# A change to a kernel

A Trainium2 kernel in Tile. Each change is traced through the code before it is run; then its result is given, and at the end why.

## The inputs

From the reference program:

~~~python
D_MODEL = 1024
BATCH = 1
SEQ = 256
DEPTH = 1
D_MIX = D_MODEL
HEAD_DIM = 64
NSA_HEADS = 8
NSA_KV_HEADS = 2
NSA_WIDTH = NSA_HEADS * HEAD_DIM
KV_W = NSA_KV_HEADS * HEAD_DIM
CONV_GROUPS = 8
CONV_WIDTH = D_MIX - NSA_WIDTH
CONV_K = 3
CMP_BLK = 32
CMP_STRIDE = 16
SEL_BLK = 64
SEL_TOPN = 8
WINDOW = 512
Q_BLK = 64
FORCE_SCORE = 1e4
REL_BUCKETS = 32
REL_MAX_DIST = 128
PEER_HEADS = 8
PEER_NKEYS = 128
PEER_EXPERTS = PEER_NKEYS * PEER_NKEYS
PEER_QDIM = 128
PEER_TOPK = 16
PEER_CHUNK = 128
EPS = 1e-6
IN_SIZES = (NSA_WIDTH, KV_W, KV_W, KV_W, KV_W, KV_W, KV_W, NSA_HEADS * 3,
            CONV_WIDTH, CONV_WIDTH, CONV_WIDTH)
IN_COLS = sum(IN_SIZES)
SPLIT_POINTS = tuple(int(v) for v in np.cumsum(IN_SIZES)[:-1])
kernel_name = 'hybrid_nsa_shortconv_peer'
_drawn_inputs = setup_inputs
def setup_inputs(seed: int = 0) -> dict:
    key = jax.random.key(seed)
    ks = jax.random.split(key, 24)
    L, D, dh = DEPTH, D_MODEL, HEAD_DIM
    def nrm(k, shape, s):
        return jax.random.normal(k, shape, jnp.float32) * s
    def gain(k, shape):
        return 1.0 + 0.05 * jax.random.normal(k, shape, jnp.float32)
    return {
        'x': nrm(ks[0], (BATCH, SEQ, D), 1.0),
        'c': nrm(ks[1], (BATCH, D), 1.0),
        'ln_mix_g': gain(ks[2], (L, D)),
        'ln_ffn_g': gain(ks[3], (L, D)),
        'w_mod': nrm(ks[4], (L, D, 6 * D), 0.5 * D ** -0.5),
        'b_mod': nrm(ks[5], (L, 6 * D), 0.02),
        'w_in': nrm(ks[6], (L, D, IN_COLS), D ** -0.5),
        'cmp_pe_k': nrm(ks[7], (L, CMP_BLK, dh), 0.1),
        'cmp_pe_v': nrm(ks[8], (L, CMP_BLK, dh), 0.1),
        'cmp_wk1': nrm(ks[9], (L, CMP_BLK * dh, dh), (CMP_BLK * dh) ** -0.5),
        'cmp_wk2': nrm(ks[10], (L, dh, dh), dh ** -0.5),
        'cmp_wv1': nrm(ks[11], (L, CMP_BLK * dh, dh), (CMP_BLK * dh) ** -0.5),
        'cmp_wv2': nrm(ks[12], (L, dh, dh), dh ** -0.5),
        'conv_w': nrm(ks[13], (L, CONV_K, 1, CONV_WIDTH), CONV_K ** -0.5),
        'norm_attn_g': gain(ks[14], (L, NSA_WIDTH)),
        'norm_conv_g': gain(ks[15], (L, CONV_WIDTH)),
        'w_out': nrm(ks[16], (L, D_MIX, D), D_MIX ** -0.5),
        'peer_wq': nrm(ks[17], (L, D, PEER_HEADS * PEER_QDIM), D ** -0.5),
        'peer_keys': nrm(ks[18], (L, PEER_HEADS, 2, PEER_NKEYS, PEER_QDIM // 2), (PEER_QDIM // 2) ** -0.5),
        'peer_u': nrm(ks[19], (L, PEER_EXPERTS, D), D ** -0.5),
        'peer_v': nrm(ks[20], (L, PEER_EXPERTS, D), PEER_HEADS ** -0.5),
        'rel_table': nrm(ks[21], (REL_BUCKETS, NSA_HEADS), 0.5),
        'ln_final_g': gain(ks[22], (D,)),
    }
def setup_inputs(seed=0):
    import zlib
    import numpy as np
    out = dict(_drawn_inputs(seed))
    spreads = {}
    factors = {'ln_ffn_g': 4.015,
     'cmp_pe_k': 8.0,
     'cmp_pe_v': 3.886,
     'norm_attn_g': 4.927,
     'norm_conv_g': 4.572}
    for name, (base, spread) in spreads.items():
        noise = np.random.default_rng([zlib.crc32(name.encode()), seed]).standard_normal(out[name].shape)
        drawn = base * np.exp(spread * noise) if base else spread * noise
        out[name] = __import__('jax').numpy.asarray(drawn.astype(out[name].dtype))
    for name, factor in factors.items():
        out[name] = (out[name] * factor).astype(out[name].dtype)
    return out
~~~

## The kernel

This version passes the check below. Parts that the changes do not touch are left out, as marked.

~~~python
import math
from contextlib import ExitStack
from itertools import chain, zip_longest
import numpy as np
import concourse.bass as bass
import concourse.tile as tile
from concourse import mybir
from concourse.masks import make_identity
F32 = mybir.dt.float32
F32R = mybir.dt.float32r
F16 = mybir.dt.float16
I32 = mybir.dt.int32
U32 = mybir.dt.uint32
AF = mybir.ActivationFunctionType
OP = mybir.AluOpType
AX = mybir.AxisListType.X
PSUM = bass.MemoryType.PSUM
DRAM = bass.MemoryType.DRAM
T = 256
D = 1024
KT_ = 8
INTER = (0, 4, 1, 5, 2, 6, 3, 7)
H = 8
NE = 128
XA = 28
XG = 62
XL = 92
NL = NE - 3
LISTS = ((0, 64, 36, 13, 48), (64, NL, 35, 12, 47))
XM = 100
# ... lines 31 to 44 left out
def layer(nc, tc, d, dbg=None):
    V, S, G, E, Q = nc.vector, nc.scalar, nc.gpsimd, nc.tensor, nc.sync
    es = ExitStack()
    def pool(name, bufs=1, space=None, stack=es, side=None):
        kw = {"space": space} if space is not None else {}
        if side:
            kw["side"] = side
        return stack.enter_context(tc.tile_pool(name=name, bufs=bufs, **kw))
    def show(name, ap):
        if dbg and name in dbg:
            Q.dma_start(dbg[name], ap)
    def mm(out, lhsT, rhs, start, stop):
        E.matmul(out, lhsT, rhs, start=start, stop=stop)
# ... lines 58 to 61 left out
    lists, room_v = {}, []
    def gather(out, rows, ix):
        G.indirect_dma_start(out=out, out_offset=None, in_=rows, in_offset=bass.IndirectOffsetOnAxis(ap=ix, axis=0))
    def weights(src, n=D):
        if isinstance(src, int):
            raw = room_v.pop(0)()
            gather(raw, vrows, lists["v"][:, src:src + 1])
        else:
            raw = wst.tile([128, n], F32, name="wraw", bufs=4)
            Q.dma_start(raw, src)
        return raw
    def mod_tile(j, k):
        return d["w_mod"][k * 128:(k + 1) * 128, j * D:(j + 1) * D]
    lanes = {}
    def in_order(ins):
        eng = ins.ins.engine
        if lanes is not None:
            if eng in lanes:
                lanes.pop(eng).close()
            lanes[eng] = ExitStack()
            lanes[eng].enter_context(tc.issue_after(ins.ins))
    def split(raw, name="w", p=wst, bufs=3, low=V):
        n = raw.shape[1]
        hi = p.tile([128, n], F32R, name=name + "hi", tag=name + "hi", bufs=bufs)
        lo = p.tile([128, n], F32R, name=name + "lo", bufs=bufs)
        if act_busy[0]:
            act_busy[0] -= 1
            V.tensor_copy(hi, raw)
        else:
            in_order(S.copy(hi, raw))
        in_order(low.tensor_sub(lo, raw, hi.bitcast(F32)))
# ... lines 93 to 95 left out
    def put(src, n=D, low=V, use=None, room=lambda: True):
        order.append((src, n, use or (lambda raw: ready.append(split(raw, low=low))), room))
    def put_out(k):
        put(d["w_out"][k], D, use=lambda raw: outs.append(split(raw, "wo", f, 5)), room=lambda: len(outs) < 5)
    def load():
        while order:
            src, n, use, room = order[0]
            col = isinstance(src, int) and taken.index(src) % 7 < 3
            if sum(c == col for *_, c in raws) >= (3 if col else RAW):
                break
            order.pop(0)
            raws.append((weights(src, n), use, room, col))
    def ahead(n=3):
        load()
        while raws and len(ready) < n and raws[0][2]():
            raw, use, *_ = raws.pop(0)
            use(raw)
            load()
    def next_weights():
        ahead()
        return ready.pop(0)
    for i in (4, 5, 0, 1, 2, 3):
        put(win[i])
    for k in range(0, KT_, 2):
        put(wv[:, k * 280:(k + 2) * 280], 560)
    for i in (6, 7):
        put(win[i])
    for c in range(4):
        for i in (16, 12, 8):
            put(win[i + c], low=G if (3 * c + (16 - i) // 4) % 2 else V)
        if c > 1:
            for k in (2 * c, 2 * c + 1):
                put_out(k)
    put_out(0)
    for k in range(1, 4):
        put(d["w_out"][k])
    for h in range(H):
# ... lines 133 to 140 stand in the diff
    for e0, _, n0, m0, m1 in LISTS:
        both, alone = list(range(e0 + m0, e0 + n0)), list(range(e0, e0 + m0)) + list(range(e0 + n0, e0 + m1))
        taken += both[:2] + [q for two in zip_longest(both[2:], alone) for q in two if q is not None]
    for q in taken:
        put(q)
    hs = ExitStack()
    hp_ = pool("hT", stack=hs, side="right")
# ... lines 148 to 155 left out
    xn = f.tile([128, 2, D], F32, name="x")
    for a in range(2):
        Q.dma_start(xn[:, a], d["x"][a * 128:(a + 1) * 128])
# ... lines 159 to 163 left out
    S.preload_act_table_set("natural_log_exp_and_others")
# ... lines 165 to 168 left out
    def rstd_steps(out, sums, n, name, rest=None, p=None):
        w = sums.shape[1]
        t = (p or aw).tile([128, 4, w], F32, name=name, bufs=1)
        V.tensor_scalar(t[:, 0], sums, 1.0 / n, EPS if rest is None else rest, op0=OP.mult, op1=OP.add)
        S.activation(t[:, 1], t[:, 0], AF.Ln)
        S.activation(t[:, 2], t[:, 1], AF.Exp, scale=-0.5)
# ... lines 175 to 185 left out
    def rstd(*args):
        for _ in rstd_steps(*args):
            pass
    cact = const.tile([128, KT_], F32, name="cact")
    ct = f.tile([128, KT_], F32, name="ct")
    S.activation(ct, vec[:, V_C:V_C + 8], AF.Exp, scale=-1.0)
    V.tensor_scalar(ct, ct, 1.0, None, op0=OP.add)
    V.reciprocal(ct, ct)
    V.tensor_mul(cact, vec[:, V_C:V_C + 8], ct)
    def gather_mod(acc, w, k):
        if k == 0:
            return V.tensor_scalar(acc, w, cact[:, 0:1], None, op0=OP.mult)
        else:
            return V.scalar_tensor_tensor(acc, w, cact[:, k:k + 1], acc, op0=OP.mult, op1=OP.add)
# ... lines 200 to 205 left out
    def mod_vec(j, acc, vb):
        o = const.tile([128, KT_], F32, name="mod%d" % j)
        V.tensor_add(o, mod_cols(acc, 0, KT_, "scc", 1), vec[:, vb:vb + KT_])
        return o
    def row_bias(row, out, queue=Q):
        queue.dma_start(out, bass.AP(tensor=d["rows"].tensor, offset=d["rows"].offset + row * D, ap=[[0, 128], [1, D]]))
    def mod_rows(acc, out, bias, psp, tag):
        for n in range(2):
            p = psp.tile([128, 512], F32, name=tag, bufs=2)
            mm(p, ones, acc[:, n * 512:(n + 1) * 512], True, True)
            V.tensor_add(out[:, n * 512:(n + 1) * 512], p, bias[:, n * 512:(n + 1) * 512])
    def macc():
        return f.tile([128, D], F32, name="macc", bufs=4)
    ms1 = f.tile([128, 2], F32, name="ms1")
    r1 = f.tile([128, 2], F32, name="r1")
# ... lines 221 to 223 left out
    rstd(r1, ms1, D, "rs1")
    xT = f.tile([128, KT_, T], F32, name="xT", tag="xT")
    for a in range(2):
        S.activation(xs[a], xn[:, a], AF.Copy, scale=r1[:, a:a + 1])
    for k in range(0, KT_, 2):
# ... lines 229 to 237 left out
    mm(p, rels.rearrange("p r h -> p (r h)"), oneh, True, True)
# ... lines 239 to 243 left out
    for k in range(KT_):
        gather_mod(acc, weights(mod_tile(1, k)), k)
    A1 = const.tile([128, KT_], F32, name="A1")
    sh1 = const.tile([128, KT_], F32, name="sh1")
    pA = mod_cols(acc, 0, KT_)
    acc = macc()
    for k in range(KT_ - 1):
        gather_mod(acc, weights(mod_tile(0, k)), k)
        if k == 4:
            V.tensor_add(A1, pA, vec[:, V_SC1:V_SC1 + KT_])
            V.scalar_tensor_tensor(A1, A1, 1.0, vec[:, V_G1:V_G1 + 8], op0=OP.add, op1=OP.mult)
    w = weights(mod_tile(0, KT_ - 1))
    for k0, k1 in ((0, 2), (2, KT_)):
        cs = slice(k0 * 128, k1 * 128)
        V.scalar_tensor_tensor(acc[:, cs], w[:, cs], cact[:, KT_ - 1:KT_], acc[:, cs], op0=OP.mult, op1=OP.add)
    ahead(1)
    hT = [hp_.tile([128, KT_, T], F32R, name=n) for n in ("hhi", "hlo")]
    for k0, k1 in ((0, 2), (2, KT_)):
        V.tensor_add(sh1[:, k0:k1], mod_cols(acc, k0, k1), vec[:, V_SH1 + k0:V_SH1 + k1])
        for k in range(k0, k1, 2):
            t = aw.tile([128, 2, T], F32, name="ht", tag="pts", bufs=2)
            for i in range(2):
                S.activation(hT[0][:, k + i], xT[:, k + i], AF.Identity, scale=A1[:, k + i:k + i + 1],
                             bias=sh1[:, k + i:k + i + 1])
            V.tensor_scalar(t[:, 0], xT[:, k], A1[:, k:k + 1], sh1[:, k:k + 1], op0=OP.mult, op1=OP.add)
            S.activation(t[:, 1], xT[:, k + 1], AF.Identity, scale=A1[:, k + 1:k + 2], bias=sh1[:, k + 1:k + 2])
            for i in range(2):
                V.tensor_sub(hT[1][:, k + i], t[:, i], hT[0][:, k + i].bitcast(F32))
    def prod3(out, whi, wlo, k_w, k_h, first, last, n=T, off=0):
        hh, hl = hT[0][:, k_h, off:off + n], hT[1][:, k_h, off:off + n]
        mm(out, whi[:, k_w * 128:(k_w + 1) * 128], hh, first, False)
        mm(out, whi[:, k_w * 128:(k_w + 1) * 128], hl, False, False)
        mm(out, wlo[:, k_w * 128:(k_w + 1) * 128], hh, False, last)
    accs = {j: macc() for j in (2, 3, 4)}
    def side_mods():
        tiles = [(j, k) for j in (2, 3, 4) for k in range(KT_)]
        def load(n):
            if n < len(tiles):
                w = f.tile([128, D], F32, name="mraw", bufs=2)
                Q.dma_start(w, mod_tile(*tiles[n]))
                loaded.append(w)
# ... lines 285 to 288 left out
        for n, (j, k) in enumerate(tiles):
            if n:
                load(n + 1)
            w = loaded.pop(0)
            if n < 8 or k == 0:
                in_order(gather_mod(accs[j], w, k))
            else:
                in_order(S.activation(w, w, AF.Copy, scale=cact[:, k:k + 1]))
                G.tensor_add(accs[j], accs[j], w)
# ... lines 298 to 300 left out
    def more_side(n):
        while nside[0] < n:
            next(side, None)
            nside[0] += 1
    def project():
        whi, wlo = next_weights()
        p = ps.tile([128, T], F32, name="pj", bufs=2)
        for k in range(KT_):
            prod3(p, whi, wlo, k, k, k == 0, k == KT_ - 1)
# ... lines 310 to 318 left out
    for s in range(2):
        Y = f.tile([128, 4, 144], F32, name="Y%d" % s)
        G.memset(Y, 0.0)
        p = project()
        Q.dma_start(Y[:, 2, 0:16], d["pe"][:, s])
# ... lines 324 to 327 left out
        Ys.append(Y)
        if s == 0:
            for i in range(2):
                Q.dma_start(cw1[i], d["cw1"][:, i])
            Q.dma_start(cw2, d["cw2"])
    def compress(s):
        hp = ps.tile([64, 3, 16], F32, name="pt", bufs=2)
        for j in range(16):
            ya = Ys[s][:, 0:3, j:j + 128].rearrange("p g (n e) -> p g n e", e=8)[:, :, :, 0]
            mm(hp, cw1[s][:, j, :], ya, j == 0, j == 15)
# ... lines 338 to 371 left out
    def keys(b):
# ... lines 373 to 377 left out
        for _ in zip_longest(*gens):
# ... lines 379 to 410 left out
    V.tensor_scalar(gate, gate, 1.0, None, op0=OP.add)
    V.reciprocal(gate, gate)
    rowi = f.tile([128, 1], F32, name="rowi")
    G.iota(rowi, pattern=[[0, 1]], base=0, channel_multiplier=1, allow_small_or_imprecise_dtypes=True)
    V.tensor_scalar(rowi, rowi, 31.0, None, op0=OP.is_ge)
# ... lines 416 to 423 left out
    class Unit:
# ... lines 425 to 428 left out
        def scores(self, g):
# ... lines 430 to 439 left out
            self.heads.append((sc, aw.tile([128, 2, T], F32, name="Sb", bufs=3)))
# ... lines 441 to 516 left out
    def add_out(p, r, a, cs):
# ... lines 518 to 520 left out
        V.tensor_add(xn[:, a, cs], xn[:, a, cs], t)
    def conv():
        bias = aw.tile([128, D], F32, name="mbias", tag="junk", bufs=1)
# ... lines 524 to 529 left out
        for c in range(4):
# ... lines 531 to 548 left out
            S.activation(mc[0][:, c], oc, AF.Copy, scale=gc)
# ... lines 550 to 558 left out
            if c == 3:
# ... lines 560 to 562 left out
                for a in range(2):
                    mm(p[:, a:a + 1], sums[:, a * 128:(a + 1) * 128], ones[:, 0:1], True, True)
# ... lines 565 to 567 left out
        for a in range(2):
            for n in range(2):
                cs = slice(n * 512, n * 512 + 512)
                p = ps.tile([128, 512], F32, name="pj", bufs=2)
                out_products(p, mc, outs, a, cs, range(4))
                yield
                add_out(p, rc, a, cs)
# ... lines 575 to 579 left out
    next(fill)
    for u, unit in enumerate(units):
        after = units[u + 1] if u + 1 < len(units) else None
        before = units[u - 1] if u else None
# ... lines 584 to 595 left out
        next(fill, None)
# ... lines 597 to 599 left out
        next(fill, None)
# ... lines 601 to 604 left out
        next(fill, None)
# ... lines 606 to 608 left out
        next(fill, None)
# ... lines 610 to 612 left out
    for _ in fill:
        pass
# ... lines 615 to 619 left out
    w = outs[4:] + [ready.pop(0) for _ in range(3)]
    parts = [(ps.tile([128, 512], F32, name="sc" if a else "pj", bufs=2), a, slice(n * 512, n * 512 + 512))
             for a in range(2) for n in range(2)]
    def part(i, ks):
        p, a, cs = parts[i]
        out_products(p, ma, w, a, cs, ks)
    ms2 = f.tile([128, 2, 8], F32, name="ms2")
    def attn_out(i, at, c0=0, c1=512):
        p, a, cs = parts[i]
        cs = slice(cs.start + c0, cs.start + c1)
        t = aw.tile([128, 512], F32, name="cot", bufs=2)[:, :c1 - c0]
        V.scalar_tensor_tensor(t, p[:, c0:c1], ra[:, a:a + 1], gt1[:, cs], op0=OP.mult, op1=OP.mult)
        yield
        V.tensor_add(xn[:, a, cs], xn[:, a, cs], t)
        yield
        j = aw.tile([128, 512], F32, name="j2", tag="junk", bufs=1)
        S.activation(j[:, :c1 - c0], xn[:, a, cs], AF.Square, accum_out=ms2[:, a, at:at + 1])
        yield
    def gather_squares(a, i):
        V.tensor_scalar(ms2[:, a, 4 + i:5 + i], ms2[:, a, i:i + 1], 1.0 / D, ms2[:, a, 3 + i:4 + i] if i else EPS,
                        op0=OP.mult, op1=OP.add)
    def diagonal(a, i, out):
        yield from rstd_steps(ms2[:, a, 7:8], ms2[:, a, i:i + 1], D, "rs2%d" % a, ms2[:, a, 3 + i:4 + i])
        V.tensor_scalar(out, ident, ms2[:, a, 7:8], None, op0=OP.mult)
    def norm_turned(a, dg):
        out = {}
        n = 2 if a else 4
        for j in range(0, 4, n):
            for i in (0, 4):
                p = ps.tile([128, n, 128], F32, name=("sc" if i else "pj") if a else "pt", bufs=2)
                for k in range(n):
                    mm(p[:, k], xn[:, a, (i + j + k) * 128:(i + j + k + 1) * 128], dg, True, True)
                    out[i + j + k] = p[:, k]
        return out
    def modulate2(a, pts):
        ts = slice(a * 128, (a + 1) * 128)
        t = macc().rearrange("p (k n) -> p k n", k=KT_)
# ... lines 657 to 661 left out
        for k in range(4):
# ... lines 663 to 665 left out
            S.activation(t[:, k + 4], pts[k + 4], AF.Identity, scale=A2[:, k + 4:k + 5], bias=sh2[:, k + 4:k + 5])
# ... lines 667 to 670 left out
    last = units[-1]
    part(0, range(3))
    part(1, range(1))
    last.turn_out(oT)
    part(1, range(1, 3))
    last.split_out(oT)
    ra = f.tile([128, 2], F32, name="ra")
    t = f.tile([128, 2], F32, name="sqt")
    V.tensor_reduce(t, sqa, axis=AX, op=OP.add)
    r = rstd_steps(ra, t, 512, "rat")
    next(r)
    last.split_out_low(oT)
    for _ in r:
        pass
# ... lines 685 to 691 left out
    next(p1)
    next(p1)
    gather_squares(0, 0)
    run(p1)
    next(p2)
    next(d0)
    next(p2)
# ... lines 699 to 703 left out
    x1d = dram.tile([128, 2, D], F32, name="x1d")
# ... lines 705 to 709 left out
    next(d1)
    next(mod0)
    run(d1)
    next(mod0)
    next(mod0)
    mod1 = modulate2(1, norm_turned(1, dg[1]))
    next(mod1)
    run(mod0, mod1)
    show("x1", xn)
    fs.close()
    sl = ExitStack()
    gp = pool("gidx")
    io1 = gp.tile([128, 128], F16, name="io1")
    lp = pool("lists")
    bt = ExitStack()
    Ba = pool("Ba", stack=bt).tile([128, XA, T], F32, name="Ba")
    us = ExitStack()
# ... lines 727 to 733 stand in the diff
    kps = pool("pstk", space=PSUM, stack=kb)
    pk = k.tile([128, H, 128], F32, name="pk")
    for hh in (slice(0, 2), slice(2, H)):
        Q.dma_start(pk[:, hh], d["pk"][:, hh])
    ahead()
    iof = k.tile([128, 128], F32, name="iof")
    G.iota(iof, pattern=[[1, 128]], base=0, channel_multiplier=0, allow_small_or_imprecise_dtypes=True)
    V.tensor_copy(io1, iof)
    keys = k.tile([128, 4, T, 2], F16, name="keys")
    io50 = k.tile([128, 50], F32, name="io50")
    S.dma_start(io50, bass.AP(tensor=d["perm"].tensor, offset=d["perm"].offset, ap=[[0, 128], [1, 50]]))
    sco = k.tile([128, 2, H, 2, 128], F32, name="sco")
    def queries():
        def score(q, h):
            p = [kps.tile([128, 2, 128], F32, name="pk", bufs=2) for s in range(2)]
            for a in range(2):
                for s in range(2):
                    half = slice(s * 64, (s + 1) * 64)
                    mm(p[s][:, a], q[half, a * 128:(a + 1) * 128], pk[half, h], True, True)
# ... lines 753 to 755 left out
        for h in range(H):
            whi, wlo = next_weights()
            p = kps.tile([128, T], F32, name="pq", bufs=2) if h else bank.tile([128, T], F32, name="oT")
            for kk in INTER:
                prod3(p, whi, wlo, kk, kk, kk == 0, kk == KT_ - 1)
# ... lines 761 to 767 left out
    def topk():
        v = k.tile([128, 16, 2, 16], F32, name="tv")
        ix = k.tile([128, 16, 2, 16], U32, name="tix")
        lo8, hi8 = slice(0, 8), slice(8, 16)
        def top16(v, ix, srcs, n):
            ms = [k.tile([128, n], F32, name="tm%d_%d" % (n, i), bufs=2) for i in range(len(srcs))]
            every = list(zip(v, ix, srcs, ms))
            for vv, _, s, _ in every:
                V.max(vv[:, lo8], s)
            for vv, ii, s, _ in every:
                V.max_index(ii[:, lo8], vv[:, lo8], s)
            yield
            for vv, _, s, m in every:
                V.match_replace(m, vv[:, lo8], s, -3.0e38)
            for vv, _, _, m in every:
                V.max(vv[:, hi8], m)
            yield
            for vv, ii, _, m in every:
                V.max_index(ii[:, hi8], vv[:, hi8], m)
            yield
        for th in (a * 8 + h for h in range(H) for a in range(2)):
            for _ in top16([v[:, th, s] for s in range(2)], [ix[:, th, s] for s in range(2)],
# ... lines 790 to 811 left out
        for th in range(0, 16, 2):
            two = range(th, th + 2)
            for _ in top16([tv[:, i] for i in two], [tp[:, i] for i in two], [cand[:, i] for i in two], 50):
# ... lines 815 to 825 left out
        tpf = kps.tile([128, 16, 16], F32, name="tpf", tag="pk", bufs=2)
        V.tensor_copy(tpf, tp)
        yield 0.00
        cid = k.tile([128, 16, 50], F32, name="cid")
        at = 0
        for a0, a1, b0, b1 in (p for g in PAIRS for p in g):
            na, nb = a1 - a0, b1 - b0
            V.tensor_tensor(cid[:, :, at:at + na * nb].rearrange("p t (a b) -> p t a b", b=nb),
                            ixf[:, :, 0, a0:a1].unsqueeze(3).to_broadcast([128, 16, na, nb]),
# ... lines 835 to 843 stand in the diff
            for g, pairs in enumerate(PAIRS):
                w_ += sum((a1 - a0) * (b1 - b0) for a0, a1, b0, b1 in pairs)
                sh, ts, rs = [128, 8, 4, w_], slice(a * 8, a * 8 + 8), slice(g * 4, g * 4 + 4)
                e = k.tile([128, 8, 4, 50], F32, name="eq", bufs=2)[:, :, :, :w_]
                V.tensor_tensor(e, tpf[:, ts, rs].unsqueeze(3).to_broadcast(sh),
                                io50[:, :w_].unsqueeze(1).unsqueeze(1).to_broadcast(sh), op=OP.is_equal)
                V.tensor_tensor(e, e, cidp[a][:, :, :w_].unsqueeze(2).to_broadcast(sh), op=OP.mult)
                V.tensor_reduce(eid[:, ts, rs], e, axis=AX, op=OP.add)
# ... lines 852 to 865 stand in the diff
        yield 9.0
    def u_tile(i):
        whi, wlo = next_weights()
        n = len(psums)
        p = psums[i % n][:, i // n % 2]
        for kk in range(KT_):
# ... lines 872 to 882 stand in the diff
    for r in rows:
# ... lines 884 to 889 stand in the diff
        if h > 1:
            next(steps)
            next(steps)
            next(steps)
# ... lines 894 to 899 stand in the diff
    for _ in steps:
# ... lines 901 to 906 stand in the diff
        for a in range(2):
            ts = slice(a * 128, (a + 1) * 128)
            E.transpose(keyT[n // 2][:, n % 2, ts], keys[:, n, ts].rearrange("p t b -> p (t b)").bitcast(F32), ident)
    tk.close()
    def doubled(ap):
        return ap.bitcast(F16).rearrange("p (n b) -> p n b", b=2)
    Bb = pool("Bb", stack=bt).tile([128, NE - XA, T], F32, name="Bb")
    B = ((Ba, 0, XA), (Bb, XA, NE))
    def parts(e0, e1):
        return [(t[:, max(e0, a) - a:min(e1, b) - a], max(e0, a)) for t, a, b in B if max(e0, a) < min(e1, b)]
    def paired(out, a, n, b, op):
        m = out.shape[2] // 2
        sh = [128, n, m, 2]
        a = a.rearrange("p (m b) -> p m b", b=2).unsqueeze(1).to_broadcast(sh) if len(a.shape) == 2 else \
            a.rearrange("p n (m b) -> p n m b", b=2)
        V.tensor_tensor(out.rearrange("p n (m b) -> p n m b", b=2), a,
                        doubled(b).unsqueeze(2).to_broadcast(sh), op=op)
# ... lines 924 to 926 left out
    class Gate:
        tb, placed, act = 0, 0, XA
        hot, sums = [], []
        def onehots(self):
            if self.tb == T // 8:
                return
            ts = slice(self.tb * 8, self.tb * 8 + 8)
            o = []
            for s, name in ((1, "o2"), (0, "o1")):
                o.append(oh.tile([128, 8, 128], F16, name=name, bufs=1 + s))
                paired(o[-1], io1, 8, keyT[0][:, s, ts], OP.is_equal)
            gw = []
            for s in range(2):
                gw.append(oh.tile([128, 8, 128], F16, name="gw%d" % s, bufs=2))
                paired(gw[-1], o[1], 8, keyT[1][:, s, ts], OP.mult)
            self.hot.append((self.tb, o[0], gw))
            self.tb += 1
        def products(self):
            tb, o2, gw = self.hot.pop(0)
            for a in range(2):
                p = gps.tile([128, 4, 128], F32, name="pg", bufs=4)
                for b in range(4):
                    mm(p[:, b], o2[:, a * 4 + b], gw[0][:, a * 4 + b], True, False)
                    mm(p[:, b], o2[:, a * 4 + b], gw[1][:, a * 4 + b], False, True)
                self.sums.append((tb * 8 + a * 4, p))
        def place(self):
            while self.sums:
                t, p = self.sums.pop(0)
                S.copy(Bb[:, self.act - XA:, t:t + 4], p[:, :, self.act:].rearrange("p t e -> p e t"))
                for b, e in parts(0, self.act):
                    b = b[:, :, t:t + 4]
                    V.tensor_tensor(b, p[:, :, e:e + b.shape[1]].rearrange("p t e -> p e t"), b, op=OP.mult)
                self.placed = t + 4
    gate = Gate()
    gate.onehots()
# ... lines 962 to 968 stand in the diff
            S.activation(b[:, n:], p[:, n:], AF.Gelu_apprx_tanh)
        if n:
            S.activation(p[:, :n], p[:, :n], AF.Gelu_apprx_tanh)
            owed.append((b[:, :n], p[:, :n]))
        gate.act = i + 1
    def settle():
        while owed:
            b, p = owed.pop(0)
            V.tensor_tensor(b, p, b, op=OP.mult)
    for i in range(XA, XG):
        gelu_tile(i)
        for _ in range((T // 8 * (i + 1 - XA) + XG - XA - 1) // (XG - XA) - (gate.tb - len(gate.hot))):
# ... lines 981 to 990 left out
    lw = pool("listwork", stack=ls)
    lps = pool("pslist", space=PSUM, side="right", stack=ls)
    used = lp.tile([128, 2, NE], F32, name="used")
    lists["act"] = lp.tile([128, NL], I32, name="ixact")
    lists["v"] = lp.tile([128, NL], I32, name="ixv")
    place = lp.tile([128, 2, NE, 2], F16, name="place")
    paired_ = [place[:, n].rearrange("p e b -> p (e b)").bitcast(F32) for n in range(2)]
    miss = lp.tile([1, 2, 4], F32, name="miss")
    missi = lp.tile([1, 1], I32, name="missi")
    e2 = lp.tile([128, 1], F32, name="e2")
    G.iota(e2, pattern=[[0, 1]], base=0, channel_multiplier=1, allow_small_or_imprecise_dtypes=True)
    e1p = lp.tile([128, 128, 2], F16, name="e1p")
    V.tensor_scalar(e1p, io1.unsqueeze(2).to_broadcast([128, 128, 2]), 1.0, None, op0=OP.add)
    e1p = e1p.rearrange("p e b -> p (e b)").bitcast(F32)
    one16 = lp.tile([128, 128], F16, name="one16")
    V.memset(one16, 1.0)
    tri = lp.tile([128, 128], F16, name="tri")
    V.tensor_scalar(tri, io1, e2, None, op0=OP.is_gt)
    same = lp.tile([128, 2, 128], F16, name="same")
    for n, t in enumerate((one16, tri)):
        V.memset(same[:, n], 0.0)
        for e0, e, *_ in LISTS:
            V.tensor_copy(same[e0:e, n, e0:e], t[e0:e, e0:e])
    def find_used(e0, e1):
        for b, e in parts(e0, e1):
# ... lines 1016 to 1039 stand in the diff
        V.scalar_tensor_tensor(t, p[:, 0], 128.0, t, op0=OP.mult, op1=OP.add)
        for name, less in (("act", 128.0 * e0), ("v", 128.0)):
            V.tensor_scalar(lists[name][:, q0:q0 + n], t, -less, 0.0, op0=OP.add, op1=OP.max)
    ready_lists = []
    def make_list():
        e1s = lw.tile([128, 128, 2], F16, name="e1s")
        V.tensor_scalar(e1s.rearrange("p e b -> p (e b)"), one16[:, 0:1].to_broadcast([128, 256]), e2, 1.0,
                        op0=OP.mult, op1=OP.add)
        e1c = keyT[1][:, 0, :128]
        for e in range(0, NE, 8):
# ... lines 1050 to 1052 left out
        f = lw.tile([128, 2, NL], F16, name="f")
        V.tensor_scalar(f, used[:, :, :NL], 0.0, None, op0=OP.is_gt)
        m = lw.tile([128, 3, NL], F16, name="m")
        V.tensor_tensor(m[:, 1], f[:, 0], f[:, 1], op=OP.mult)
        V.tensor_tensor(m[:, 0], f[:, 0], m[:, 1], op=OP.subtract)
        V.tensor_tensor(m[:, 2], f[:, 1], m[:, 1], op=OP.subtract)
        V.memset(place, 255.0)
        yield 4.0
# ... lines 1061 to 1067 stand in the diff
        pos, ends = (x.rearrange("p (c e) -> p c e", c=3) for x in (pos_[:, :3 * NL], pos_[:, 3 * NL:]))
        for c in range(3):
            mm(pos[:, c], tri, m[:, c], True, False)
            for b in range(c):
                mm(pos[:, c], cs[:, b], same[:NL, 0, :NL], False, False)
            mm(pos[:, c], cs[:, c], same[:NL, 1, :NL], False, True)
# ... lines 1074 to 1089 stand in the diff
        for n in range(2):
            V.tensor_copy(place[:, n, :NL], pi[:, 1 + n].unsqueeze(2).to_broadcast([128, NL, 2]))
        yield 6.0
        pt = keyT[0][:, 0].rearrange("p (n e) -> p n e", n=2)
        for n in range(2):
            E.transpose(pt[:, n], paired_[n], ident)
        psb = lw.tile([128, 2, 128], F32, name="placeTs")
        S.copy(psb, pt)
        for n, (_, _, n0, m0, m1) in enumerate(LISTS):
            V.tensor_scalar(miss[:, n, 0:1], ends[0:1, 1, n:n + 1], n0 * 128.0, None, op0=OP.is_gt)
# ... lines 1100 to 1104 left out
        plp = keyT[0][:, 1].rearrange("p (n e) -> p n e", n=2)
        for n in range(2):
            E.transpose(plp[:, n], psb[:, n], ident)
        yield 3.0
        for e0, e, _, _, n in LISTS:
            n += n % 2
            p = lps.tile([128, 2, n], F32, name="numbers%d" % e0, tag="sums")
            yield from list_part(p, lw, (plp[:, 0], plp[:, 1]), e1c, e0, e, e0, n)
            yield 3.0
# ... lines 1114 to 1127 stand in the diff
            for b, e0 in parts(max(stored[0], l0), min(e, l1)):
                at = (1 + e0 - l0) * 128
                Q.dma_start(r[at:at + b.shape[1] * 128].rearrange("(e p) t -> p e t", p=128), b)
        stored[0] = e
    def columns_of(e, count=1):
        (b, _), = parts(e, e + 4 * count)
        b = b.rearrange("p e t -> p (e t)")
        return b.rearrange("p (a n) -> p a n", n=D) if count > 1 else b
    picked = {}
    def list_of(q):
        return int(q >= LISTS[1][0])
    g2 = columns_of(0)
    held = list(range(8, 56)) + list(range(60, 104)) + list(range(120, 124))
    x1, lnf, y = columns_of(108, 2), columns_of(116), columns_of(8, 2)
    held_v = [columns_of(4), columns_of(56), columns_of(104)]
    def wst_raw():
        return wst.tile([128, D], F32, name="wraw", bufs=4)
    def column(t):
        return lambda: t
    room_v += [column(held_v[n % 7]) if n % 7 < 3 else wst_raw for n in range(len(taken))]
    def pick():
        q = later.pop(0)
        (t, _), = parts(held[0], held[0] + 1)
        held.pop(0)
        gather(t[:, 0], rows[list_of(q)], lists["act"][:, q:q + 1])
        picked[q] = t[:, 0]
# ... lines 1154 to 1161 stand in the diff
            V.tensor_tensor(b, p, b, op=OP.mult)
        if i == XM - 4:
# ... lines 1164 to 1175 stand in the diff
            for _ in range(1 + (i % 3 == 0)):
# ... lines 1177 to 1187 stand in the diff
    us.close()
    vp = pool("picked", side="right")
    vps = pool("psout", space=PSUM, side="right")
    acc = [[vps.tile([128, 512], F32, name="acc%d%d" % (a, n)) for n in range(2)] for a in range(2)]
    begun = [False, False]
    def split_acts(src, cs):
        ah = vp.tile([128, T], F32R, name="ah", bufs=4)
        al = vp.tile([128, T], F32R, name="al", bufs=4)
        S.copy(ah[:, cs], src[:, cs])
        V.tensor_sub(al[:, cs], src[:, cs], ah[:, cs].bitcast(F32))
        return ah, al
    def out_tile(acts, w, a, ns=(0, 1), stop=False):
        (ah, al), (vh, vl) = acts, w
        ts = slice(a * 128, (a + 1) * 128)
        for j, (l, r) in enumerate(((ah, vh), (ah, vl), (al, vh))):
            for n in ns:
                mm(acc[a][n], l[:, ts], r[:, n * 512:(n + 1) * 512], j == 0 and not begun[a], stop and j == 2)
        begun[a] = True
    def columns(halves):
        return slice(128 * halves[0], 128 * halves[-1] + 128)
# ... lines 1208 to 1215 stand in the diff
    n0 = len(picked)
# ... lines 1217 to 1230 stand in the diff
        else:
            for a in halves:
                out_tile(acts, w, a, stop=n == ends_at[a])
    for n in range(2):
        for acts, w in last:
            out_tile(acts, w, 1, (n,), acts is last[-1][0])
    def rest_of_list():
        with ExitStack() as rest:
# ... lines 1239 to 1242 left out
            for n, (e0, e, _, _, q0) in enumerate(LISTS):
                q0 = min(q0 + q0 % 2, e - e0)
                n = e - e0 - q0
                p = xps.tile([128, 2, n + n % 2], F32, name="xnumbers%d" % e0)
                for _ in list_part(p, xp, paired_, e1p, e0, e, e0 + q0, n + n % 2):
                    pass
                row_numbers(p[:, :, :n], e0, e0 + q0, xp, n)
            begun[:] = [False, False]
            for q in range(NL):
                halves = [a for a in range(2) if a not in halves_of(q)]
                if halves:
                    raw = wst.tile([128, D], F32, name="wraw", bufs=4)
                    gather(raw, vrows, lists["v"][:, q:q + 1])
                    w = split(raw)
                    t = vp.tile([128, T], F32, name="picked", bufs=6)
                    gather(t, rows[list_of(q)], lists["act"][:, q:q + 1])
                    acts = split_acts(t, columns(halves))
                    for a in halves:
                        out_tile(acts, w, a, stop=q == NL - 1)
# ... lines 1262 to 1264 left out
    def residual(fin, a, n, c0=0, c1=512):
        cs = slice(n * 512 + c0, n * 512 + c1)
        t = fin.tile([128, c1 - c0], F32, name="ft%d" % c0)
        V.tensor_mul(t, acc[a][n][:, c0:c1], g2[:, cs])
        yield
        V.tensor_add(x1[:, a, cs], x1[:, a, cs], t)
        yield
    def squares(ms, a, i, c0, c1, out):
        S.activation(out[:, :c1 - c0], x1[:, a, c0:c1], AF.Square, accum_out=ms[:, a, i:i + 1])
    def mean(ms, a, i):
        V.tensor_scalar(ms[:, a, 4 + i:5 + i], ms[:, a, i:i + 1], 1.0 / D, ms[:, a, 3 + i:4 + i] if i else EPS,
                        op0=OP.mult, op1=OP.add)
    def norm(fin, ms, a, i):
        return rstd_steps(ms[:, a, 7:8], ms[:, a, i:i + 1], D, "rs3%d" % a, ms[:, a, 3 + i:4 + i], fin)
    def store(a, eng, c0, c1):
        eng.dma_start(d["out"][a * 128:(a + 1) * 128, c0:c1], y[:, a, c0:c1])
    def tail(fin):
# ... lines 1282 to 1298 stand in the diff
        next(nrm)
        next(rb)
        next(nrm)
        next(ra)
        squares(ms, 1, 1, 512, 768, junk)
# ... lines 1304 to 1323 stand in the diff
    bt.close()
    es.close()
def _onehot():
    dist = 255 - np.arange(384)
    n = np.maximum(dist, 0)
    ratio = np.log(np.maximum(n, 1).astype(np.float32) / np.float32(16)) / np.float32(math.log(128 / 16))
    large = 16 + (ratio.astype(np.float32) * np.float32(16)).astype(np.int32)
# ... lines 1331 to 1344 left out
def _layout(x, c, ln_mix_g, ln_ffn_g, w_mod, b_mod, w_in, cmp_pe_k, cmp_pe_v, cmp_wk1, cmp_wk2, cmp_wv1, cmp_wv2,
# ... lines 1346 to 1364 left out
    return {k: ac(v) for k, v in {
# ... lines 1366 to 1369 left out
        "pk": np.asarray(peer_keys)[0].transpose(1, 3, 0, 2).reshape(128, 8, 128),
# ... lines 1371 to 1373 left out
def kernel(**inputs):
    import concourse.bacc as _bacc
    from concourse.bass_utils import run_bass_kernel_spmd as _run
# ... lines 1377 to 1381 left out
    d["out"] = nc.dram_tensor("out", (T, D), F32, kind="ExternalOutput").ap()
# ... lines 1383 to 1385 left out
    return r.results[0]["out"].reshape(1, T, D)
~~~

## The check

Each version is built for the chip and then run in the instruction-level simulator with its race detector on. The run must end, and the outputs must be finite and agree with the reference within bounds. A version can fail by a data race, a semaphore race, a deadlock, NaN or inf, wrong values, a read of memory that it has not written, or a refusal by the build. The simulator fills memory that was never written with NaN and refuses most reads of bytes that still belong to an earlier tile. Tile gives a tile its slot at its first write; tiles of one tag take their slots in the order in which the code first writes them, while other ready work may be reordered; a deadlock over slots is found when the kernel is built.

## Change 1, to the kernel above

~~~diff
--- before.py
+++ after.py
@@ -133,8 +133,6 @@
         put(d["wq"][h], low=G if h < 3 else V)
     for i in range(NE):
         put(d["ut"][i], low=G if i < XL else V)
-        if i < 3 * KT_ and i % 3 == 2:
-            put(mod_tile(5, i // 3), D, use=lambda raw: last_gate(raw))
     for i in range(NL, NE):
         put(d["v"][i])
     taken = []
@@ -727,7 +725,6 @@
     ps = pool("psg", space=PSUM, stack=us)
     psums = [ps.tile([128, 2, T], F32, name="ps%d" % n) for n in range(2)]
     acc5d = dram.tile([128, D], F32, name="acc5d")
-    nmod = [0]
     tk = ExitStack()
     k = pool("topk", stack=tk)
     kb = ExitStack()
@@ -835,9 +832,10 @@
                             ixf[:, :, 1, b0:b1].unsqueeze(2).to_broadcast([128, 16, na, nb]), op=OP.add)
             at += na * nb
         cidp = [kps.tile([128, 8, 50], F32, name="cid%d" % a, tag="pq", bufs=2) for a in range(2)]
+        yield 2.60
         for a in range(2):
             S.copy(cidp[a], cid[:, a * 8:a * 8 + 8])
-        yield 2.60
+        yield 0.50
         eid = k.tile([128, 16, 16], F32, name="eid")
         for a in range(2):
             w_ = 0
@@ -852,14 +850,15 @@
                 yield 0.3 + 0.08 * w_
         show("eid", eid)
         show("w16", w)
-        ei = k.tile([128, 3, T], I32, name="ei")
-        V.tensor_copy(ei[:, 0], eid.rearrange("p t j -> p (t j)"))
-        V.tensor_scalar(ei[:, 1], ei[:, 0], 7, None, op0=OP.logical_shift_right)
-        V.tensor_scalar(ei[:, 2], ei[:, 0], 127, None, op0=OP.bitwise_and)
+        ei0 = kps.tile([128, T], I32, name="ei0", tag="pk", bufs=2)
+        ei = kps.tile([128, 2, T], I32, name="ei", tag="pq", bufs=2)
+        V.tensor_copy(ei0, eid.rearrange("p t j -> p (t j)"))
+        V.tensor_scalar(ei[:, 0], ei0, 7, None, op0=OP.logical_shift_right)
+        V.tensor_scalar(ei[:, 1], ei0, 127, None, op0=OP.bitwise_and)
         two = lambda ap: ap.unsqueeze(2).to_broadcast([128, T, 2])
         for n in range(2):
-            V.tensor_copy(keys[:, n], two(ei[:, 1 + n]))
-        ws = k.tile([128, T], F32, name="ws")
+            V.tensor_copy(keys[:, n], two(ei[:, n]))
+        ws = kps.tile([128, T], F32, name="ws", tag="pk", bufs=2)
         V.tensor_scalar(ws, w.rearrange("p t j -> p (t j)"), GSC, None, op0=OP.mult)
         V.tensor_copy(keys[:, 2], two(ws))
         V.tensor_tensor(keys[:, 3], two(ws), keys[:, 2], op=OP.subtract)
@@ -872,11 +871,17 @@
             prod3(p, whi, wlo, kk, kk, kk == 0, kk == KT_ - 1)
         return p
     acc5 = k.tile([128, D], F32, name="acc5")
-    def last_gate(raw):
-        gather_mod(acc5, raw, nmod[0])
-        nmod[0] += 1
-        if nmod[0] == KT_:
-            Q.dma_start(acc5d, acc5)
+    raw5 = []
+    def last_gate(i):
+        n, r = divmod(i + 5, 3)
+        if r == 0 and n - 1 < KT_:
+            raw5.append(k.tile([128, D], F32, name="raw5", bufs=2))
+            Q.dma_start(raw5[-1], mod_tile(5, n - 1))
+        n, r = divmod(i, 3)
+        if r == 0 and 0 < n <= KT_:
+            gather_mod(acc5, raw5[n - 1], n - 1)
+            if n == KT_:
+                Q.dma_start(acc5d, acc5)
     rows = [dram.tile([(1 + e - e0) * 128, T], F32, name="rows%d" % e0) for e0, e, *_ in LISTS]
     zero = lp.tile([128, T], F32, name="zero")
     G.memset(zero, 0.0)
@@ -884,6 +889,7 @@
         S.dma_start(r[0:128], zero)
     credit = [0.0]
     steps = topk()
+    last_gate(-2)
     for h, _ in enumerate(queries()):
         if h == H:
             S.activation(Ba[:, 0], u_tile(0), AF.Gelu_apprx_tanh)
@@ -894,6 +900,7 @@
     show("sco", sco)
     for i in range(1, XA):
         S.activation(Ba[:, i], u_tile(i), AF.Gelu_apprx_tanh)
+        last_gate(i)
         credit[0] += FREE
         while credit[0] > 0:
             credit[0] -= next(steps, 9.0)
@@ -901,6 +908,7 @@
         pass
     kb.close()
     bs.close()
+    first = u_tile(XA)
     kt = pool("pskey", space=PSUM, stack=us)
     keyT = [kt.tile([128, 2, T], F32, name="keyT%d" % n) for n in range(2)]
     for n in range(4):
@@ -962,7 +970,7 @@
     gate.onehots()
     owed = []
     def gelu_tile(i):
-        p = u_tile(i)
+        p = first if i == XA else u_tile(i)
         gate.place()
         n, b = gate.placed, Bb[:, i - XA]
         if n < T:
@@ -1016,24 +1024,27 @@
             V.tensor_reduce(used[:, :, e:e + b.shape[1]].rearrange("p a e -> p e a"),
                             b.rearrange("p e (a t) -> p e a t", a=2), axis=AX, op=OP.max, apply_absolute_value=True)
     def list_part(p, work, pl, e1, e0, e, q0, n):
-        last = None
-        for c0 in list(range(e0, e, 8)) + [None]:
-            if c0 is not None:
+        starts, chunks = list(range(e0, e, 8)), []
+        for n_ in range(len(starts) + 2):
+            if n_ < len(starts):
+                c0 = starts[n_]
                 w = min(8, e - c0)
                 cs = slice(c0, c0 + w)
-                r = work.tile([128, 8, 128], F16, name="oneR", bufs=2)
+                r = work.tile([128, 8, 128], F16, name="oneR", bufs=3)
                 paired(r[:, :w], io1, w, pl[0][:, cs], OP.is_equal)
-                q = work.tile([128, 8, n], F16, name="oneQ%d" % n, tag="oneQ", bufs=1)
+                q = work.tile([128, 8, n], F16, name="oneQ%d" % n, tag="oneQ", bufs=2)
                 paired(q[:, :w], io1[:, q0:q0 + n], w, pl[1][:, cs], OP.is_equal)
-                t = work.tile([128, 8, 2, n], F16, name="oneT%d" % n, tag="oneT", bufs=2)
+                t = work.tile([128, 8, 2, n], F16, name="oneT%d" % n, tag="oneT", bufs=3)
+                paired(t[:, :w, 0], q[:, :w], w, e1[:, cs], OP.mult)
+                chunks.append((c0, w, r, q, t))
+            if 0 <= n_ - 1 < len(starts):
+                _, w, _, q, t = chunks[n_ - 1]
                 S.activation(t[:, :w, 1], q[:, :w], AF.Copy, scale=e2)
-                paired(t[:, :w, 0], q[:, :w], w, e1[:, cs], OP.mult)
-                yield 1.7
-            if last:
-                l0, lw_, r0, t0 = last
-                for c in range(lw_):
-                    mm(p, r0[:, c], t0[:, c].rearrange("p k q -> p (k q)"), l0 + c == e0, l0 + c == e - 1)
-            last = c0 is not None and (c0, w, r, t)
+            if n_ >= 2:
+                l0, w, r, _, t = chunks[n_ - 2]
+                for c in range(w):
+                    mm(p, r[:, c], t[:, c].rearrange("p k q -> p (k q)"), l0 + c == e0, l0 + c == e - 1)
+            yield 1.5
     def row_numbers(p, e0, q0, work, n):
         t = work.tile([128, n], F32, name="rowf%d" % n, tag="rowf")
         V.tensor_copy(t, p[:, 1])
@@ -1061,7 +1072,7 @@
         sums = lps.tile([128, 3, 128], F32, name="sums")[:NL]
         for c in range(3):
             mm(sums[:, c], m[:, c], one16, True, True)
-        cs = lw.tile([NL, 3, 128], F16, name="cs")
+        cs = lw.tile([NL, 3, 128], F16, name="cs", tag="oneR", bufs=3)
         V.tensor_copy(cs, sums)
         yield 4.0
         pos_ = lps.tile([128, 3 * NL + 6], F32, name="pos")
@@ -1074,16 +1085,16 @@
         for c in range(3):
             for b in range(c + 1):
                 mm(ends[:, c], cs[:, b], same[:NL, 0, 0:NL:LISTS[1][0]], b == 0, b == c)
-        t = lw.tile([128, 3, NL], F32, name="t3", tag="t3")
+        t = lw.tile([128, 3, NL], F32, name="t3", tag="oneR", bufs=3)
         V.tensor_tensor(t, pos, m, op=OP.mult)
-        un = lw.tile([128, NL], F32, name="un")
+        un = lw.tile([128, NL], F32, name="un", tag="oneR", bufs=3)
         V.tensor_tensor(un, f[:, 0], m[:, 2], op=OP.add)
         V.tensor_scalar(un, un, -16384.0, 16384.0, op0=OP.mult, op1=OP.add)
         for c in range(3):
             V.tensor_tensor(un, un, t[:, c], op=OP.add)
         e0 = LISTS[1][0]
         V.tensor_scalar(un[:, e0:], un[:, e0:], 128.0 * e0, None, op0=OP.add)
-        pi = lw.tile([128, 3, NL], I32, name="pi", tag="t3")
+        pi = lw.tile([128, 3, NL], I32, name="pi", tag="oneR", bufs=3)
         V.tensor_copy(pi[:, 0], un)
         V.tensor_scalar(pi[:, 1], pi[:, 0], 127, None, op0=OP.bitwise_and)
         V.tensor_scalar(pi[:, 2], pi[:, 0], 7, None, op0=OP.logical_shift_right)
@@ -1114,14 +1125,18 @@
             row_numbers(p, e0, e0, lw, n)
             yield 1.2
             ready_lists.append(e0)
+            log.append(-i_[0])
     stored = [0]
     def gate_rows(acc5, out):
+        yield
         V.tensor_scalar(out, out, 1.0 / GSC, None, op0=OP.mult)
         V.tensor_scalar(acc5, acc5, 1.0 / GSC, None, op0=OP.mult)
-        for n in range(2):
-            cs = slice(n * 512, n * 512 + 512)
-            p = keyT[n].rearrange("p a t -> p (a t)")
+        yield
+        parts_ = [(keyT[n].rearrange("p a t -> p (a t)"), slice(n * 512, n * 512 + 512)) for n in range(2)]
+        for p, cs in parts_:
             mm(p, ones, acc5[:, cs], True, True)
+        yield
+        for p, cs in parts_:
             V.tensor_add(out[:, cs], p, out[:, cs])
     def store_rows(e):
         for r, (l0, l1, *_) in zip(rows, LISTS):
@@ -1154,8 +1169,9 @@
     later = list(taken)
     work = make_list()
     credit[0] = 0.0
-    log = []
+    log, i_ = [], [0]
     for i in range(XG, NE):
+        i_[0] = i
         gelu_tile(i)
         if len(owed) > 1:
             b, p = owed.pop(0)
@@ -1164,12 +1180,14 @@
             acc5 = columns_of(4)
             Q.dma_start(acc5, acc5d)
             row_bias(1, g2)
-        if i == XM:
-            gate_rows(acc5, g2)
+            gated = gate_rows(acc5, g2)
+            next(gated)
+        if i >= XM and len(ready_lists) == 2:
+            next(gated, None)
         if i % 2 == 0 or i > NE - 4:
             due = min(NL, i - 2, 8 * (i - XG) // 3 if i < 92 else 78 + 4 * (i - 90) // 3)
             store_rows(max(stored[0], due))
-        credit[0] += 2.7
+        credit[0] += 2.5 if i + 3 < XL else 1.3
         while credit[0] > 0:
             credit[0] -= next(work, 9.0)
         if ready_lists and stored[0] >= LISTS[1][0]:
@@ -1177,11 +1195,13 @@
                 if len(picked) < NA and held[0] < stored[0] - 2:
                     log.append(i)
                     pick()
-    print("picks from", log[:1], "picked", len(picked), "stored", stored[0], "lists", ready_lists)
+    print("picks from", [x for x in log if x<0],[x for x in log if x>0][:1], "picked", len(picked), "stored", stored[0], "lists", ready_lists)
     assert len(ready_lists) == 2
     for _ in work:
         pass
     settle()
+    for _ in gated:
+        pass
     store_rows(NL)
     ls.close()
     hs.close()
@@ -1208,8 +1228,16 @@
     def halves_of(q):
         e0, _, n0, m0, m1 = LISTS[list_of(q)]
         return [a for a, (q0, q1) in enumerate(((0, n0), (m0, m1))) if q0 <= q - e0 < q1]
+    sources = [(Bb[:, i - XA], [0, 1]) for i in range(NL, NE)] + [(q, halves_of(q)) for q in taken]
+    split_ahead = []
+    def next_acts():
+        while sources and len(split_ahead) < 3:
+            t, halves = sources.pop(0)
+            split_ahead.append((split_acts(picked.pop(t) if isinstance(t, int) else t, columns(halves)), halves))
+        return split_ahead.pop(0)
+    S.preload_act_table_set("natural_log_exp_and_others")
     for i in range(NL, NE):
-        acts = split_acts(Bb[:, i - XA], slice(0, T))
+        acts, _ = next_acts()
         w = next_weights()
         for a in range(2):
             out_tile(acts, w, a)
@@ -1217,14 +1245,12 @@
     ends_at = {a: max(n for n, q in enumerate(taken) if a in halves_of(q)) for a in range(2)}
     last = []
     for n, q in enumerate(taken):
-        while later and len(taken) - len(later) < n0 + 2 + (n + 1) * 6 // 10:
+        while later and len(taken) - len(later) < n0 + 4 + (n + 1) * 6 // 10:
             pick()
         if n == 40:
             Q.dma_start(x1, x1d)
             row_bias(2, lnf)
-            S.preload_act_table_set("natural_log_exp_and_others")
-        t, halves = picked.pop(q), halves_of(q)
-        acts = split_acts(t, columns(halves))
+        acts, halves = next_acts()
         w = next_weights()
         if n >= len(taken) - 3:
             last.append((acts, w))
@@ -1282,17 +1308,14 @@
         ms = fin.tile([128, 2, 8], F32, name="ms")
         run(residual(fin, 0, 0))
         squares(ms, 0, 0, 0, 512, junk)
-        G.tensor_mul(y[:, 0, :512], x1[:, 0, :512], lnf[:, :512])
         run(residual(fin, 0, 1))
         squares(ms, 0, 1, 512, 1024, junk)
-        G.tensor_mul(y[:, 0, 512:], x1[:, 0, 512:], lnf[:, 512:])
         mean(ms, 0, 0)
         res, nrm = residual(fin, 1, 0), norm(fin, ms, 0, 1)
         next(res)
         next(nrm)
         next(res)
         squares(ms, 1, 0, 0, 512, junk)
-        G.tensor_mul(y[:, 1, :512], x1[:, 1, :512], lnf[:, :512])
         ra, rb = residual(fin, 1, 1, 0, 256), residual(fin, 1, 1, 256, 512)
         next(nrm)
         next(ra)
@@ -1304,20 +1327,19 @@
         mean(ms, 1, 0)
         next(rb)
         squares(ms, 1, 2, 768, 1024, junk)
+        V.tensor_mul(y[:, 1, :512], x1[:, 1, :512], lnf[:, :512])
         r0, r1 = ms[:, 0, 7:8], ms[:, 1, 7:8]
-        V.tensor_scalar(y[:, 0, :512], y[:, 0, :512], r0, None, op0=OP.mult)
-        store(0, Q, 0, 512)
         mean(ms, 1, 1)
         nrm = norm(fin, ms, 1, 2)
         next(nrm)
-        S.activation(y[:, 0, 512:], y[:, 0, 512:], AF.Copy, scale=r0)
-        store(0, Q, 512, 1024)
-        V.tensor_mul(y[:, 1, 512:], x1[:, 1, 512:], lnf[:, 512:])
+        next(nrm)
+        V.scalar_tensor_tensor(y[:, 0], x1[:, 0], r0, lnf, op0=OP.mult, op1=OP.mult)
+        store(0, Q, 0, 1024)
         run(nrm)
-        S.activation(y[:, 1, :384], y[:, 1, :384], AF.Copy, scale=r1)
-        store(1, Q, 0, 384)
-        V.tensor_scalar(y[:, 1, 384:], y[:, 1, 384:], r1, None, op0=OP.mult)
-        store(1, S, 384, 1024)
+        S.activation(y[:, 1, :512], y[:, 1, :512], AF.Copy, scale=r1)
+        store(1, Q, 0, 512)
+        V.scalar_tensor_tensor(y[:, 1, 512:], x1[:, 1, 512:], r1, lnf[:, 512:], op0=OP.mult, op1=OP.mult)
+        store(1, S, 512, 1024)
     with ExitStack() as ts:
         tail(pool("fin", stack=ts))
     rest_of_list()
~~~

### Trace

1. Inventory, in diff order.
- The eight `put(mod_tile(5, ...))` and `nmod` go.
- `S.copy(cidp...)` moves behind a yield.
- `ei0`, `ei`, `ws` move to PSUM tags `pk` and `pq`.
- `last_gate(i)` loads into `raw5` (2 bufs in `k`) and gathers from it.
- `first = u_tile(XA)` is issued before `keyT` exists.
- `list_part` becomes three-stage, with `oneR` 3, `oneQ` 2, `oneT` 3.
- `cs`, `t`, `un`, `pi` share tag `oneR`.
- `gate_rows` becomes a generator held until both lists are ready.
- Credit falls to 2.5, then 1.3.
- `next_acts` splits activations ahead; the pick quota and table preload move.
- The tail's multiplies are fused or moved.

2. `last_gate` by hand. The call with -2 gives divmod(3,3) = (1,0) and loads tile 0; divmod(-2,3) = (-1,1), so no gather. i=1 loads tile 1; i=3 gathers tile 0 with k=0, which initialises `acc5`. i=4 loads tile 2 into tile 0's slot, already read. Middle: i=13 loads tile 5, i=12 gathers tile 3. Last: i=19 loads tile 7; i=24 gathers it and sends `acc5` to `acc5d`. The loop reaches 27, so all eight tiles are consumed before `tk.close()`. `raw5[n-1]` always exists before its gather.

3. PSUM moves in `topk`. `ei` is 2*256*4 = 2048 bytes, exactly one bank; `ei0` and `ws` are 1024. Tags stay at two banks each, since PSUM tiles pad to a bank. Third in `pq` after the two `cid` tiles, `ei` needs `cid0`, last read in the a=0 `eid` loop before it. `ws` needs `tpf`'s slot, last read in the same loops. The writes are 4-byte, as the Trainium skill's PSUM page requires. `V.tensor_tensor(keys[:, 3], two(ws), keys[:, 2], ...)` has one PSUM input, within the limit of one. VectorE alone touches these. Closed.

4. Space. `topk` gains 8192 bytes of `raw5` and loses 3072 + 1024. `listwork` gains about 2048 + 768 + 1536 and loses 768 + 1500 + 500. Totals cannot be formed from the printed lines; both growths are small.

5. `first`. With two `psums`, i=28 selects `psums[0][:, 0]`. `gelu_tile(28)` takes it through `p = first if i == XA`, so no weight is popped twice. The bank's other half (i=26) was complete before on the in-order PE, and its readers are tile-tracked. `kb` is closed already; `keyT` comes from a new pool and overlaps no `psums`.

6. `list_part` slots. List 0 has 8 chunks and 10 trips. Trip 0 writes r0, q0, t0. Trip 1 writes chunk 1, and ScalarE fills t0's second plane from q0. Trip 2 writes q2 into q0's slot, whose reader came in trip 1, then runs chunk 0's matmuls. Trip 3 writes r3 and t3 into slots freed by those matmuls. Trips 8 and 9 drain chunks 6 and 7. In list 1 the last w is 5 (120..124), and stop lands on `e - 1` = 124. Both planes of t are written before their matmul. No cycle exists.

7. The shared `oneR` tag: cs, t, un fill three slots; the largest, t, is 3*125*4 = 1500 bytes under 2048. `pi` waits for cs, whose last readers are the `ends` matmuls, issued before `t` is written. r0, r1, r2 follow t, un, pi, all read before. Does any later line read cs, t or un? `V.tensor_copy(pi[:, 0], un)` is the last read of un, and it precedes r1. Closed.

8. `gate_rows` overwrites both `keyT` banks, which hold `plp` and `e1c`. `len(ready_lists) == 2` puts every list read before it in code order. The first `next` at i=96 issues nothing; the next three scale, multiply and add. The later `for _ in gated` drains what remains.

9. Could `acc5 = columns_of(4)` be overwritten by the delay? `held_v[0]` is also columns 4, and the first `taken` gather goes there. With about 3 ready and 4 raw buffers, that gather is traced near i=124. Credit is 67.5 through i=88, then 1.3 a trip. The lists cost 2*(10*1.5 + 4.2) = 38.4, after 17 of printed fixed yields and 16 `find_used` steps whose cost is in left-out lines. At about 2.2 each the total is near 91 to 95, so the lists end around i=106 to 110 and the gate three trips later, some ten trips early. The passing version bounds this only loosely: its lists had to end before i=100 with credit 102.6, so a worst case reaches 122 and would clash. This remains a risk, not a finding.

10. Do picks suffice? `n0` is now counted after three `next_acts` calls have popped two entries, and the quota adds 4 where it added 2, which matches. At trip n, entry n+2 is needed; at n=92 all 95 are needed: n0 + 4 + 55 in whole picks, so about 38 picks must exist by the loop's end. List 0 is ready near i=92 to 96 and the pace is 4/3 a trip, giving about 40 or more if `NA` (left out) permits. The margin is thin but positive. `held` has 96 columns for 95 picks.

11. `ah`/`al` with 4 bufs: acts n, n+1, n+2 are live, and the new one takes the slot of n-2, already multiplied. At the end `last` holds three and nothing more is allocated. No slot deadlock.

12. Tail. `y` row 0 is written whole by one fused op before `store(0, Q, 0, 1024)`; row 1 is written in halves that match their stores. `x1[:, 1, :512]` is complete after the second `next(res)`. The removed GpSimd products of row 0 have no remaining reader, and that of `y[:, 1, :512]` is now made on VectorE before its reader. The a=0 norm has had its four `next` calls, as when r0 was first used. The new ops have SBUF inputs that all start at partition 0.

13. Weighing: no certain fault appears. The riskiest new access is the late read of `acc5` in columns 4 against the v gather; the readiness test plus the credit arithmetic places it earlier. Second is the pick quota. The forecast is that the version passes.

Verdict before the run: it passes the check (chance of passing: 77 in 100).

### Result

The version passed the check.

## Why change 1 passed

A near version produced NaN or inf:

~~~text
NonfiniteError: keyT0_3755 has 8192 nan elements, 6.25%
~~~

From that version to this one:

~~~diff
--- before.py
+++ after.py
@@ -1031,5 +1031,5 @@
                 w = min(8, e - c0)
                 cs = slice(c0, c0 + w)
-                r = work.tile([128, 8, 128], F16, name="oneR", bufs=2)
+                r = work.tile([128, 8, 128], F16, name="oneR", bufs=3)
                 paired(r[:, :w], io1, w, pl[0][:, cs], OP.is_equal)
                 q = work.tile([128, 8, n], F16, name="oneQ%d" % n, tag="oneQ", bufs=2)
@@ -1073,5 +1073,5 @@
         for c in range(3):
             mm(sums[:, c], m[:, c], one16, True, True)
-        cs = lw.tile([NL, 3, 128], F16, name="cs")
+        cs = lw.tile([NL, 3, 128], F16, name="cs", tag="oneR", bufs=3)
         V.tensor_copy(cs, sums)
         yield 4.0
@@ -1086,7 +1086,7 @@
             for b in range(c + 1):
                 mm(ends[:, c], cs[:, b], same[:NL, 0, 0:NL:LISTS[1][0]], b == 0, b == c)
-        t = lw.tile([128, 3, NL], F32, name="t3")
+        t = lw.tile([128, 3, NL], F32, name="t3", tag="oneR", bufs=3)
         V.tensor_tensor(t, pos, m, op=OP.mult)
-        un = lw.tile([128, NL], F32, name="un")
+        un = lw.tile([128, NL], F32, name="un", tag="oneR", bufs=3)
         V.tensor_tensor(un, f[:, 0], m[:, 2], op=OP.add)
         V.tensor_scalar(un, un, -16384.0, 16384.0, op0=OP.mult, op1=OP.add)
@@ -1095,5 +1095,5 @@
         e0 = LISTS[1][0]
         V.tensor_scalar(un[:, e0:], un[:, e0:], 128.0 * e0, None, op0=OP.add)
-        pi = lw.tile([128, 3, NL], I32, name="pi", tag="t3")
+        pi = lw.tile([128, 3, NL], I32, name="pi", tag="oneR", bufs=3)
         V.tensor_copy(pi[:, 0], un)
         V.tensor_scalar(pi[:, 1], pi[:, 0], 127, None, op0=OP.bitwise_and)
@@ -1126,4 +1126,5 @@
             yield 1.2
             ready_lists.append(e0)
+            log.append(-i_[0])
     stored = [0]
     def gate_rows(acc5, out):
@@ -1169,6 +1170,7 @@
     work = make_list()
     credit[0] = 0.0
-    log = []
+    log, i_ = [], [0]
     for i in range(XG, NE):
+        i_[0] = i
         gelu_tile(i)
         if len(owed) > 1:
@@ -1181,5 +1183,5 @@
             gated = gate_rows(acc5, g2)
             next(gated)
-        if i >= XM:
+        if i >= XM and len(ready_lists) == 2:
             next(gated, None)
         if i % 2 == 0 or i > NE - 4:
@@ -1194,9 +1196,11 @@
                     log.append(i)
                     pick()
-    print("picks from", log[:1], "picked", len(picked), "stored", stored[0], "lists", ready_lists)
+    print("picks from", [x for x in log if x<0],[x for x in log if x>0][:1], "picked", len(picked), "stored", stored[0], "lists", ready_lists)
     assert len(ready_lists) == 2
     for _ in work:
         pass
     settle()
+    for _ in gated:
+        pass
     store_rows(NL)
     ls.close()
~~~

The fragile place is the reuse of both `keyT` banks. While the lists are built, `keyT[0][:, 1]` holds `plp` and `keyT[1][:, 0, :128]` holds `e1c`, and `list_part` reads both through `doubled(...)` as F16 up to its last chunk. `gate_rows` then writes `ones` x `acc5` over all 512 columns of each bank.

Tile orders accesses as traced, so a matmul traced before the remaining reads simply replaces their data. The rule comes from the code: the last list read must be traced before that matmul. `if i >= XM and len(ready_lists) == 2:` ensures it, because `ready_lists.append(e0)` follows each list's last read. `for _ in gated: pass` finishes whatever is left.

The near version had only `if i >= XM:`. With one `next` at 96, its scaling came at 100 and its matmuls at 101, whatever the lists' state. The message's 8192 at 6.25% implies 131072 elements, twice the 65536 F32 values of `keyT0`. That is the size, 128 x 8 x 64 x 2, of the broadcast F16 operand in `paired(r[:, :w], io1, w, pl[0][:, cs], OP.is_equal)`, and 8192 is one of its 16 values per partition, repeated 64 times on 128 partitions. The message names no instruction, but this read in `list_part`, taking gate sums as F16 pairs, fits its count. The tag changes that differ as well leave `keyT` alone.

The kernel before this change had traced its last list reads of `keyT` before `if i == XM:`, as its pass implies.

On a chip. No chip run of this version is shown, and a pass in the simulator leaves that open.

The trace in hindsight. The forecast was right. Step 8 decided it, by tying the overwrite of `plp` and `e1c` to `len(ready_lists) == 2`. Step 9's "its lists had to end before i=100" is too strong: only their last `keyT` reads had to be traced within the credit of 102.6. The yields after that read (1.7 + 3.0 + 1.2 = 5.9) and the new list yields (38.4 against 35.6) raise the bound to 111.3, so the printed lines put the second list's readiness at i=122 at the latest, the number step 9 gives, and the gate's last step at 125. Its "4 raw buffers" is the printed `bufs=4`, but how far the loads run ahead rests on `RAW`, which is left out, and its "about 2.2 each" is a guess. In the simulator, the result settles the doubts on `acc5` in columns 4, the pick quota and the space.

To carry over. When work that overwrites a shared PSUM bank is triggered by a fixed trip number while the pace of the bank's readers is changed, check that the trigger tests the readers' completion, and that a drain after the loop covers a late finish.
